# A change to a kernel

A Trainium2 kernel in raw Bass. Each change is traced through the code before it is run; then its result is given, and at the end why.

## The inputs

From the reference program:

~~~python
D_MODEL = 1024
BATCH = 1
SEQ = 512
DEPTH = 1
NORM_EPS = 1e-6
RW_HEADS = 8
RW_HEAD_DIM = 64
RW_WIDTH = RW_HEADS * RW_HEAD_DIM
DECAY_LORA = 64
AAA_LORA = 64
GATE_LORA = 160
RW_GN_EPS = 64e-5
RW_SHIFT_WIDTH = 3 * RW_WIDTH + DECAY_LORA + AAA_LORA + GATE_LORA
MLA_HEADS = 8
QK_NOPE = 64
QK_ROPE = 32
V_DIM = 64
Q_LORA = 384
KV_LORA = 256
ROPE_BASE = 10000.0
Q_BLOCK = 128
ATTN_SCALE = 1.0 / math.sqrt(QK_NOPE + QK_ROPE)
IN_WIDTH = RW_SHIFT_WIDTH + Q_LORA + KV_LORA + QK_ROPE + 2 * D_MODEL
PEER_HEADS = 8
N_KEYS = 128
N_EXPERTS = N_KEYS * N_KEYS
PEER_TOPK = 16
D_QUERY = 256
TOKEN_BLOCK = 128
kernel_name = "hybrid_rwkv7_mla_peer_block"
~~~

The reference program's inputs, by name, type and shape:

~~~text
x: float32 [1, 512, 1024]
positions: int32 [1, 512]
norm1_w: float32 [1024]
w_in: float32 [1024, 4544]
rw_mu: float32 [1824]
rw_w0: float32 [512]
rw_w2: float32 [64, 512]
rw_a0: float32 [512]
rw_a2: float32 [64, 512]
rw_g2: float32 [160, 512]
rw_k_k: float32 [512]
rw_k_a: float32 [512]
rw_r_k: float32 [8, 64]
rw_ln_w: float32 [512]
rw_ln_b: float32 [512]
rw_w_o: float32 [512, 1024]
mla_q_norm_w: float32 [384]
mla_w_uq: float32 [384, 768]
mla_kv_norm_w: float32 [256]
mla_w_ukv: float32 [256, 1024]
mla_qn_nope_w: float32 [64]
mla_qn_pe_w: float32 [32]
mla_kn_nope_w: float32 [64]
mla_kn_pe_w: float32 [32]
mla_w_o: float32 [512, 1024]
w_out: float32 [1024, 1024]
norm2_w: float32 [1024]
peer_w_query: float32 [1024, 2048]
peer_sub_keys: float32 [8, 2, 128, 128]
peer_u: float32 [16384, 1024]
peer_v: float32 [16384, 1024]
~~~

## The kernel

This version passes the check below. Parts that the changes do not touch are left out, as marked.

~~~python
from contextlib import ExitStack
import numpy as np
import concourse.bass as bass
from concourse import mybir
F32 = mybir.dt.float32
F16 = mybir.dt.float16
I32 = mybir.dt.int32
U32 = mybir.dt.uint32
ALU = mybir.AluOpType
ACT = mybir.ActivationFunctionType
AX = mybir.AxisListType
P = 128
T = 512
D = 1024
KT = D // P
# ... lines 16 to 18 left out
C = 64
NCH = T // C
NPR = NCH * RT
HALF = [slice(0, 64), slice(64, 128)]
GN_EPS = 64e-5
Q_LORA, KV_LORA, ROPE = 384, 256, 32
HEADS, NOPE, QK = 8, 64, 96
TT = T // P
PH, NK, TOPK = 8, 128, 16
# ... lines 28 to 31 left out
Q_COL = 1824
KV_COL = Q_COL + Q_LORA
KPE_COL = KV_COL + KV_LORA
# ... lines 35 to 46 left out
CONST_AT = {name: (sum(c for _, c in CONSTS[:n]), cols) for n, (name, cols) in enumerate(CONSTS)}
NCONST = sum(c for _, c in CONSTS)
def constant_array():
    a = np.zeros((P, NCONST), np.float32)
    def put(name, m):
        at, cols = CONST_AT[name]
        a[:m.shape[0], at:at + cols] = m
# ... lines 54 to 77 left out
    def link(ins):
        n[0] += 1
        ins.then_inc(sem, 1)
        eng.wait_ge(sem, n[0])
    return link
def diagonal(bd, e, other=False):
# ... lines 84 to 94 stand in the diff
        if n >= 4:
            sp.wait_ge(self.lo_ready, n - 3)
        m = columns.shape[-1]
        sp.dma_start(self.raw[n % 4][:, :, 0:m], columns).then_inc(self.ld[n % 4], 16)
    def split_hi(self, act, n, m=P):
        act.wait_ge(self.ld[n % 4], 16 * (n // 4 + 1))
        if n >= 4:
            act.wait_ge(self.done, n - 3)
        act.activation(self.hi[:, n % 4, :, 0:m], self.raw[n % 4][:, :, 0:m], ACT.Copy, scale=SCALE).then_inc(self.hi_ready, 1)
    def split_lo(self, dve, n, m=P):
# ... lines 105 to 120 stand in the diff
        self.stored = [k.sem(f"gates_stored{s}") for s in range(4)]
        self.ready = k.sem("gates_ready")
    def place(self, split, first, out_kb):
        self.split, self.first, self.out = split, first, self.k.view(out_kb, [4, T])
    def tile(self, m):
        return self.first + m
    def columns(self, m):
        col = (GA_COL, GB_COL)[m % 2] + m // 2 * P
        return self.w_in[:, :, col:col + P]
    def finish(self, act, m, bank):
        act.wait_ge(self.split.done, self.tile(m) + 1)
        if m >= 4:
            act.wait_ge(self.stored[m % 4], m // 4 * 16)
        act.activation(self.out[:, m % 4], self.k.ps[:, bank], ACT.Sigmoid, scale=1 / SCALE).then_inc(self.ready, 1)
        act.wait_ge(self.ready, m + 1)
        act.dma_start(self.store_to[m], self.out[:, m % 4]).then_inc(self.stored[m % 4], 16)
def phase_norm_and_rwkv_in(nc, k, io):
    x = k.view(64, [KT, T])
    sq = k.view(80, [KT, T])
    ring = [k.view(96 + 4 * s, [KT, P]) for s in range(4)]
    raw = [k.view(112 + 3 * s, [T + 1]) for s in range(2)]
# ... lines 142 to 144 left out
    x_hi, x_lo = k.xn_parts
    w_in = io["w_in"].rearrange("(k p) n -> p k n", p=P)
    NB = 3
    with nc.Block() as block:
        x_ld = [k.sem(f"x_ld{n}") for n in range(KT)]
        small_ld, sq_ready, ss_done, rt_ready, rstd_ready = map(k.sem, ("small_ld", "sq_ready", "ss_done", "rt_ready", "rstd_ready"))
        w = Split(k, "w_in", ring, 124, x_hi, x_lo)
        proj_done = w.done
# ... lines 153 to 155 left out
        def _(sp):
            for n in range(KT):
                sp.dma_start(x[:, n], io["xT"][n * P:(n + 1) * P, :]).then_inc(x_ld[n], 16)
                if n == 0:
                    sp.dma_start(k.consts[:, :], io["consts"]).then_inc(small_ld, 16)
                    sp.dma_start(k.vecs[:, :], io["vecs"]).then_inc(small_ld, 16)
            for n, (col, m) in enumerate(RW_COLS):
                w.load(sp, n, w_in[:, :, col:col + m])
        @block.scalar
        def _(act):
# ... lines 166 to 168 left out
            for n in range(2):
                w.split_hi(act, n)
# ... lines 171 to 173 left out
            for n in range(KT):
                act.wait_ge(xn_ready, n + 1)
                act.activation(x_hi[:, n], xn[:, n], ACT.Copy).then_inc(hi_ready, 1)
            for n, (_, m) in enumerate(RW_COLS):
                if n + 2 < len(RW_COLS):
                    w.split_hi(act, n + 2, RW_COLS[n + 2][1])
# ... lines 180 to 183 left out
                act.activation(raw[n % 2][0:m, 1:T + 1], k.ps[0:m, 1 + n % NB], ACT.Copy, scale=1 / SCALE).then_inc(raw_ready, 1)
        @block.vector
        def _(dve):
            dve.memset(raw[0][:, 0:1], 0.0).then_inc(pad_ready, 1)
            dve.memset(raw[1][:, 0:1], 0.0).then_inc(pad_ready, 1)
# ... lines 189 to 191 left out
            for n in range(2):
                w.split_lo(dve, n)
# ... lines 194 to 199 left out
            for n in range(KT):
                dve.wait_ge(hi_ready, n + 1)
                dve.tensor_tensor(x_lo[:, n], xn[:, n], x_hi[:, n], ALU.subtract).then_inc(lo_ready, 1)
            for n, (_, m) in enumerate(RW_COLS):
                if n + 2 < len(RW_COLS):
                    w.split_lo(dve, n + 2, RW_COLS[n + 2][1])
# ... lines 206 to 208 left out
                prev, cur = raw[n % 2][0:m, 0:T], raw[n % 2][0:m, 1:T + 1]
# ... lines 210 to 214 left out
        def _(pe):
            pe.wait_ge(small_ld, 32)
            for n in range(KT):
                pe.wait_ge(sq_ready, n + 1)
                last = pe.matmul(k.ps[:, 0], k.const("ones"), sq[:, n], start=n == 0, stop=n == KT - 1)
            last.then_inc(ss_done, 1)
            for n, (_, m) in enumerate(RW_COLS):
                if n >= NB:
                    pe.wait_ge(raw_ready, n - NB + 1)
                w.products(pe, n, k.ps[0:m, 1 + n % NB], m, x_ready=None if n else (hi_ready, lo_ready))
def phase_rwkv_prepare(nc, k, io):
# ... lines 226 to 235 left out
    ps = k.ps
    gates = k.gates = Gates(k, io)
    with nc.Block() as block:
        w = Split(k, "w_gates", [k.view(64 + 4 * s, [KT, P]) for s in range(4)], 88, *k.xn_parts)
        gates.place(w, 0, 80)
# ... lines 241 to 248 left out
        def _(sp):
            sp.dma_start(w2a2[0:64], io["rw_w2"]).then_inc(lora_ld, 16)
            sp.dma_start(w2a2[64:128], io["rw_a2"]).then_inc(lora_ld, 16)
            sp.dma_start(g2a, io["rw_g2"][0:P, :]).then_inc(lora_ld, 16)
            sp.dma_start(g2b[0:32], io["rw_g2"][P:160, :]).then_inc(lora_ld, 16)
            for m in range(GATES_IN_PREPARE):
                w.load(sp, m, gates.columns(m))
        @block.scalar
        def _(act):
# ... lines 258 to 260 left out
            for m in range(GATES_IN_PREPARE):
                w.split_hi(act, m)
# ... lines 263 to 281 left out
            for m in range(GATES_IN_PREPARE):
                gates.finish(act, m, m)
# ... lines 284 to 287 left out
        def _(pool):
            pool.wait_ge(w.done, GATES_IN_PREPARE)
            for bd in (kt_bd, at_bd, bt_bd):
                if bd is bt_bd:
                    for m in range(GATES_IN_PREPARE):
                        pool.wait_ge(gates.stored[m], 16)
                for e in range(2):
                    pool.memset(diagonal(bd, e, other=True), 0.0)
        @block.vector
        def _(dve):
# ... lines 298 to 303 left out
            for m in range(GATES_IN_PREPARE):
                w.split_lo(dve, m)
# ... lines 306 to 329 left out
            for m in range(GATES_IN_PREPARE):
                dve.wait_ge(gates.stored[m], 16)
# ... lines 332 to 338 left out
        def _(pe):
# ... lines 340 to 355 left out
            for m in range(GATES_IN_PREPARE):
                pe.wait_ge(g_ready, m + 1)
                w.products(pe, m, ps[:, m])
            for j in range(RT):
                pe.wait_ge(rk_ready, j + 1)
                pe.wait_ge(gates.ready, GATES_IN_PREPARE)
                pe.matmul(ps[:, j], k.const("head_ones"), a[:, j], start=True, stop=True).then_inc(rk_done, 1)
def phase_delta_rule(nc, k, io):
# ... lines 364 to 366 left out
    at_bd, bt_bd, kt_bd, v_bd, AabT_bd, Bt_bd = (k.view(64 + 16 * n, [NPR, P]) for n in range(6))
    ArbT, y, KV = k.view(160, [NPR, C]), k.view(168, [RT, T]), k.view(176, [NPR, C])
    GR = 4
    GP = NPR // GR
    AakT_bd, Kt_bd, Vt_bd = (k.view(184 + 4 * n, [GP, P]) for n in range(3))
    Vt, ArkT = k.view(48, [GP, C]), k.view(50, [GP, C])
# ... lines 373 to 378 stand in the diff
    def mask(name, rows, n):
        m = k.const(name)[rows]
        return m.unsqueeze(1).to_broadcast([m.shape[0], n, C])
    def group(x, g):
        return x[:, g * GP:(g + 1) * GP]
    def bank(n, rows=slice(0, P), cols=GP * C):
        return ps[rows, n, 0:cols].rearrange("p (n t) -> p n t", t=C)
    def wide_product(pe, out, stationary, moving, n, q, last=RT - 1, stop=True):
# ... lines 387 to 396 left out
    units = [(name, by, g) for g in range(GR) for name, by in KINDS]
    def done(by, name, g):
        return sum(b == by for _, b, _ in units[:units.index((name, by, g)) + 1])
    LV = len(LEVELS) - 1
    NX = LV * GR
    with nc.Block() as block:
        zero_ready, zero2_ready, v_ready, product_done, dve_out, act_out = map(
            k.sem, ("zero_ready", "zero2_ready", "v_ready", "product_done", "dve_out", "act_out"))
        first_in, first_ready, first_bd, first_done, first_out = map(k.sem, ("first_in", "first_ready", "first_bd", "first_done", "first_out"))
        x_done, x_out, xb_out, t_done, t_out, tt_done, tt_out, tb_out = map(
# ... lines 407 to 412 stand in the diff
                for e in range(2):
                    last = pool.memset(diagonal(bd, e, other=True), 0.0)
                last.then_inc(zero_ready, 1)
            pool.wait_ge(v_ready, 1)
            for bd in (ST_bd, SA_bd):
                for e in range(2):
                    last = pool.memset(diagonal(bd, e, other=True), 0.0)
            last.then_inc(zero_ready, 1)
        @block.tensor
        def _(pe):
            transposed = {"V": v_bd, "K": kt_bd, "B": bt_bd}
            inner = {"RV": (AakT_bd, Vt), "KV": (Kt_bd, Vt), "YV": (Vt_bd, ArkT)}
            for u, (name, _, g) in enumerate(units):
                if u >= 8:
                    before = units[u - 8]
                    pe.wait_ge(dve_out if before[1] == "dve" else act_out, done(before[1], before[0], before[2]))
# ... lines 429 to 431 left out
                if name == "RV":
                    pe.wait_ge(dve_out, done("dve", "k1", g))
                    pe.wait_ge(act_out, done("act", "V", g))
                    pe.wait_ge(zero2_ready, 1)
                if name == "KV":
                    pe.wait_ge(act_out, done("act", "K", g))
                if name == "YV":
                    pe.wait_ge(dve_out, done("dve", "k1", g))
# ... lines 440 to 451 left out
            pe.wait_ge(act_out, done("act", "YV", GR - 1))
            pe.wait_ge(dve_out, done("dve", "RV", GR - 1))
            for g in range(GR):
# ... lines 455 to 459 left out
            for n in range(NX + 2):
                if n < NX:
                    g = n % GR
                    if n < GR:
                        pe.wait_ge(first_out, GR)
                    else:
                        pe.wait_ge(t_out, n - GR + 1)
                    if n >= 2:
                        pe.wait_ge(x_out, n - 1)
                    group_products(pe, n % 2, AabT_bd, Tm, g * GP).then_inc(x_done, 1)
                m = n - 1
                if 0 <= m < NX - GR:
                    g = m % GR
                    pe.wait_ge(x_out, m + 1)
                    if m >= GR:
                        pe.wait_ge(tb_out, m - GR + 1)
                    if m >= 2:
                        pe.wait_ge(t_out, m - 1)
                    group_products(pe, 2 + m % 2, TmT_bd, X, g * GP).then_inc(t_done, 1)
                m = n - 2
                if m >= 0:
                    g = m % GR
                    pe.wait_ge(xb_out, m + 1)
                    if m >= GR:
                        pe.wait_ge(tt_out, m - GR + 1)
                    if m >= 2:
# ... lines 486 to 506 stand in the diff
                if c >= 2:
                    pe.wait_ge(y_out, c - 1)
                for j in range(RT):
                    last = wide_product(pe, 6 + c % 2, SA_bd[:, j], ArbT, c * RT + j, j, stop=not c)
# ... lines 511 to 516 stand in the diff
                last = act.activation(diagonal(v_bd, e), by_chunk(v[HALF[e]]), ACT.Copy)
            last.then_inc(v_ready, 1)
            act.wait_ge(v_ready, 1)
            act.wait_ge(zero2_ready, 1)
            for u, (name, by, g) in enumerate(units):
                if by != "act":
                    continue
# ... lines 524 to 539 left out
            for g in range(GR):
# ... lines 541 to 544 left out
            for g in range(GR):
                act.wait_ge(first_done, g + 1)
                act.activation(group(Tm, g), bank(g), ACT.Copy).then_inc(first_out, 1)
            for n in range(NX + 2):
                if n < NX:
                    act.wait_ge(x_out, n + 1)
                    if n >= GR:
                        act.wait_ge(tt_done, n - GR + 1)
                    for e in range(2):
                        last = act.activation(diagonal(group(X_bd, n % GR), e), group(X, n % GR)[HALF[e]], ACT.Copy)
                    last.then_inc(xb_out, 1)
                m = n - 2
                if m >= 0:
                    act.wait_ge(tt_out, m + 1)
# ... lines 559 to 565 stand in the diff
                for e in range(2):
                    last = act.activation(diagonal(SA_bd, e), SA[HALF[e]], ACT.Copy)
                last.then_inc(sab_out, 1)
                if c < NCH - 1:
                    act.wait_ge(s_out, c + 1)
                    act.wait_ge(y_done, c + 1)
                    for e in range(2):
                        last = act.activation(diagonal(ST_bd, e), ST[HALF[e]], ACT.Copy)
                    last.then_inc(stb_out, 1)
        @block.vector
        def _(dve):
            for bd in (AakT_bd, Kt_bd, Vt_bd):
                for e in range(2):
                    last = dve.memset(diagonal(bd, e, other=True), 0.0)
            last.then_inc(zero2_ready, 1)
            dve.wait_ge(v_ready, 1)
            for u, (name, by, g) in enumerate(units):
                if by != "dve":
                    continue
# ... lines 585 to 598 left out
            dve.wait_ge(dve_out, done("dve", "RV", GR - 1))
            for g in range(GR):
# ... lines 601 to 603 left out
            for g in range(GR):
                dve.wait_ge(first_in, g + 1)
                dve.tensor_tensor(group(TmT, g), group(TmT, g), mask("fold", slice(0, P), GP), ALU.add).then_inc(first_ready, 1)
            for n in range(NX + 2):
                if n < NX:
                    dve.wait_ge(x_done, n + 1)
                    if n >= GR:
                        dve.wait_ge(t_done, min(n - GR + 1, NX - GR))
                        dve.wait_ge(xb_out, n - GR + 1)
                    dve.tensor_tensor(group(X, n % GR), bank(n % 2), mask(f"level{LEVELS[n // GR + 1]}", slice(0, P), GP),
                                      ALU.mult).then_inc(x_out, 1)
                m = n - 1
                if 0 <= m < NX - GR:
                    dve.wait_ge(t_done, m + 1)
                    if m >= GR:
                        dve.wait_ge(t_out, m - GR + 1)
                    dve.tensor_tensor(group(Tm, m % GR), group(Tm, m % GR), bank(2 + m % 2), ALU.add).then_inc(t_out, 1)
                m = n - 2
                if m >= 0:
                    dve.wait_ge(tt_done, m + 1)
                    if m >= GR:
                        dve.wait_ge(tb_out, m - GR + 1)
                        dve.wait_ge(tt_out, m - GR + 1)
# ... lines 627 to 632 stand in the diff
                    dve.wait_ge(r_done, c)
                    dve.tensor_tensor(R, bank(0, cols=RT * C), RV[:, now], ALU.add).then_inc(r_out, 1)
                dve.wait_ge(sa_done, c + 1)
                if c:
                    dve.wait_ge(s_done, c)
                    dve.wait_ge(sab_out, c)
                dve.tensor_copy(SA, bank(1, cols=RT * C)).then_inc(sa_out, 1)
                if c < NCH - 1:
# ... lines 641 to 644 left out
                    dve.tensor_tensor(tmp, bank(2, cols=RT * C), W if c else KV[:, now], ALU.add).then_inc(s_in, 1)
# ... lines 646 to 653 left out
                dve.tensor_tensor(own, own, bank(6 + c % 2, cols=RT * C), ALU.add).then_inc(y_out, 1)
# ... lines 655 to 657 left out
    ps = k.ps
# ... lines 659 to 661 left out
    def _(pe):
        for j in range(RT):
            pe.matmul(ps[:, j], k.const("head_ones"), y[:, j], start=True, stop=True).then_inc(mean_done, 1)
        for j in range(RT):
            pe.wait_ge(dev2_ready, j + 1)
            pe.matmul(ps[:, 4 + j], k.const("head_ones"), sq[:, j], start=True, stop=True).then_inc(var_done, 1)
    @block.scalar
    def _(act):
        for j in range(RT):
            act.wait_ge(dev_ready, j + 1)
            act.activation(sq[:, j], d[:, j], ACT.Square).then_inc(dev2_ready, 1)
        for j in range(RT):
            act.wait_ge(var_done, j + 1)
            act.activation(s[:, j], ps[:, 4 + j], ACT.Sqrt, scale=1.0 / 64, bias=k.eps[:, 1:2]).then_inc(sd_ready, 1)
    @block.vector
    def _(dve):
        link = chained(dve, gn_chain)
        for j in range(RT):
            dve.wait_ge(mean_done, j + 1)
            dve.scalar_tensor_tensor(d[:, j], ps[:, j], -1.0 / 64, y[:, j], ALU.mult, ALU.add).then_inc(dev_ready, 1)
        early_vector(dve)
        dve.wait_ge(sd_ready, RT)
        dve.wait_ge(dev_ready, RT)
        link(dve.reciprocal(s[:, :], s[:, :]))
        link(dve.tensor_tensor(d[:, :], d[:, :], s[:, :], ALU.mult))
        for j in range(RT):
            last = dve.tensor_scalar(d[:, j], d[:, j], k.vec("rw_ln_w", j), k.vec("rw_ln_b", j), ALU.mult, ALU.add)
        link(last)
        link(dve.tensor_tensor(d[:, :], d[:, :], bonus[:, :], ALU.add))
        link(dve.tensor_tensor(yg[:, :], d[:, :], g[:, :], ALU.mult))
    return dev_ready, sd_ready
def phase_rwkv_out_and_mla_project(nc, k, io):
# ... lines 694 to 700 left out
    hsq, hsd = k.view(136, [2, T]), k.view(140, [2, T])
    pos, ang, turns, red = k.view(144, [T], I32), k.view(146, [T]), k.view(148, [T]), k.view(150, [T])
    w_in = io["w_in"].rearrange("(k p) n -> p k n", p=P)
    cols = [(Q_COL + n * P, P) for n in range(5)] + [(KPE_COL, ROPE)]
    rope = slice(NOPE, QK)
    items = [("k", 0)] + [("q", h) for h in range(HEADS)] + [("k", h) for h in range(1, HEADS)]
# ... lines 707 to 713 stand in the diff
    C3 = float(TWO_PI - C1 - C2)
    MAGIC = 1.5 * 2 ** 23
# ... lines 716 to 722 stand in the diff
            k.sem, ("up_ld", "pos_ld", "down_ready", "dsq_ready", "dss_done", "dsd_ready", "down_normed"))
        ang_ready, sin_ready, cos_in, head_done, head_ready, hsq_ready, hss_done, hsd_ready, head_normed = map(
            k.sem, ("ang_ready", "sin_ready", "cos_in", "head_done", "head_ready", "hsq_ready", "hss_done", "hsd_ready", "head_normed"))
        swap_done, roped_ready, mla_chain, v_done, v_ready, kpe_copied = map(
            k.sem, ("swap_done", "roped_ready", "mla_chain", "v_done", "v_ready", "kpe_copied"))
        @block.sync
        def _(sp):
            sp.dma_start(pos[0:QK], io["positions"].to_broadcast([QK, T])).then_inc(pos_ld, 16)
            for n, (col, m) in enumerate(cols):
                w.load(sp, n, w_in[:, :, col:col + m])
# ... lines 733 to 739 stand in the diff
            pe.wait_ge(dev_ready, RT)
            pe.wait_ge(sd_ready, RT)
            for n in range(5):
                w.products(pe, n, ps[:, n])
            for n in range(5):
                pe.wait_ge(dsq_ready, n + 1)
# ... lines 746 to 749 left out
            def main(i):
# ... lines 751 to 760 left out
                else:
                    if h == 0:
                        w.products(pe, 5, out[rope], ROPE)
# ... lines 764 to 779 left out
                          start=True, stop=True).then_inc(swap_done, 1)
            pe.wait_ge(dsd_ready, 2)
            for i in range(18):
                if i < 16:
                    main(i)
                if 1 <= i <= 16:
                    squares(i - 1)
# ... lines 787 to 793 stand in the diff
            for t in range(TT):
                if t >= 2:
                    pe.wait_ge(v_ready, t - 1)
                else:
                    pe.wait_ge(gates.ready, 2 * KT)
                for f in range(2):
                    last = pe.matmul(ps[:, 6 + t % 2], down[:, 3 + f, t * P:(t + 1) * P],
# ... lines 801 to 803 left out
        def _(act):
            for n in range(4):
                w.split_hi(act, n, m_of[n])
            for n in range(5):
                act.wait_ge(w.done, n + 1)
                act.activation(sq[:, n], ps[:, n], ACT.Square, scale=1 / SCALE).then_inc(dsq_ready, 1)
                act.activation(down[:, n], ps[:, n], ACT.Copy, scale=1 / SCALE).then_inc(down_ready, 1)
                if n < 4:
                    w.split_hi(act, n + 4, m_of[n + 4])
# ... lines 813 to 820 left out
            for i in range(17):
# ... lines 822 to 831 left out
                    for at, scale in parts:
                        last = act.activation((Q if kind == "q" else K)[at, h], ps[at, i % 2], ACT.Copy, scale=scale)
                    last.then_inc(head_ready, 1)
                if i:
                    m = rows[i - 1]
                    act.wait_ge(hss_done, i)
                    if i >= 3:
# ... lines 839 to 845 stand in the diff
                act.wait_ge(gates.stored[s], 2 * KT // 4 * 16)
            for t in range(TT):
                act.wait_ge(v_done, t + 1)
                act.activation(V[:, t], ps[:, 6 + t % 2], ACT.Copy).then_inc(v_ready, 1)
        @block.vector
        def _(dve):
            link = chained(dve, mla_chain)
            for n in range(4, 6):
                w.split_lo(dve, n, m_of[n])
# ... lines 855 to 868 left out
            for n in range(6, 8):
                w.split_lo(dve, n)
# ... lines 871 to 887 left out
            for i in range(17):
# ... lines 889 to 899 left out
                if len(cols) + 2 + i < len(m_of):
                    w.split_lo(dve, len(cols) + 2 + i)
        @block.gpsimd
        def _(pool):
            pool.wait_ge(roped_ready, len(roped))
            for h in range(1, HEADS):
                pool.tensor_copy(K[rope, h], K[rope, 0]).then_inc(kpe_copied, 1)
def phase_attention_and_merge(nc, k, io):
# ... lines 908 to 915 left out
    gates = k.view(152, [2 * KT, T])
    ring = [k.view(at_kb, [KT, P]) for at_kb in (184, 188, 192, 80)]
# ... lines 918 to 920 left out
    PER = len(units) // KT
    ps = k.ps
    with nc.Block() as block:
# ... lines 924 to 930 left out
        def _(sp):
            sp.dma_start(w_a, part(io["rw_w_o"])).then_inc(w_a_ld, 16)
            sp.dma_start(gates, io["gate_acts"].rearrange("m p t -> p m t")).then_inc(gates_ld, 16)
            sp.dma_start(w_b, part(io["mla_w_o"])).then_inc(w_b_ld, 16)
            for n in range(KT):
                if n == 4:
                    sp.dma_start(hT, io["xT"].rearrange("(k p) n -> p k n", p=P)).then_inc(x_ld, 16)
                if n >= 4:
                    sp.wait_ge(h_done, n - 3)
                sp.dma_start(ring[n % 4], w_out[:, :, n * P:(n + 1) * P]).then_inc(ring_ld[n % 4], 16)
        @block.tensor
        def _(pe):
# ... lines 943 to 975 left out
            for u in range(len(units) + 2):
# ... lines 977 to 980 left out
                if u < len(units):
                    if u == 0:
                        pe.wait_ge(w_a_ld, 16)
                    branch(u // PER, u % PER, w_a, yg)
# ... lines 985 to 1001 left out
        def _(dve):
# ... lines 1003 to 1024 left out
            for u in range(len(units) + 1):
# ... lines 1026 to 1030 left out
                if u >= PER and u % PER == 0:
                    n = u // PER - 1
                    dve.wait_ge(gates_ld, 16)
                    dve.wait_ge(branch_done, n + 1)
                    dve.tensor_tensor(mixed[:, n], gates[:, 2 * n], ps[:, 6 + n % 2], ALU.mult).then_inc(part_ready, 1)
            def add(n):
                dve.wait_ge(part_ready, KT + n + 1)
                dve.tensor_tensor(mixed[:, n], mixed[:, n], gates[:, 2 * n + 1], ALU.add).then_inc(mixed_ready, 1)
            for n in range(KT):
                dve.wait_ge(branch_done, KT + n + 1)
                g = gates[:, 2 * n + 1]
# ... lines 1042 to 1080 left out
def route_scores(block, k, io):
    hT, hn, h_hi, h_lo = k.view(32, [KT, T]), k.view(0, [KT, T]), k.view(16, [KT, T], F16), k.view(24, [KT, T], F16)
    ring = [k.view(48 + 4 * s, [KT, P]) for s in range(4)]
# ... lines 1084 to 1090 left out
    ps = k.ps
    query = Split(k, "w_q", ring, 152, h_hi, h_lo)
    subk_ld, ss_done, rt_ready, rstd_ready, hn_ready, hi_ready, lo_ready = map(
        k.sem, ("subk_ld", "ss_done", "rt_ready", "rstd_ready", "hn_ready", "hi_ready", "lo_ready"))
    q_done = query.done
    q_out, sc_done, sc_out, top_step = map(k.sem, ("q_out", "sc_done", "sc_out", "top_step"))
    @block.sync
    def _(sp):
        sp.dma_start(subk, io["sub_keysT"]).then_inc(subk_ld, 16)
        for n in range(2 * PH):
            query.load(sp, n, w_q[:, :, n * P:(n + 1) * P])
    @block.tensor
    def _(pe):
        pe.matmul(ps[:, 0], k.const("ones"), total, start=True, stop=True).then_inc(ss_done, 1)
        def scores(n):
            pe.wait_ge(q_out, n + 1)
            if n >= 2:
                pe.wait_ge(sc_out, n - 1)
            for t in range(TT):
                last = pe.matmul(ps[:, 3 + n % 2, t * P:(t + 1) * P], qT[:, n % 2, t * P:(t + 1) * P], subk[:, n],
                                 start=True, stop=True)
            last.then_inc(sc_done, 1)
        pe.wait_ge(subk_ld, 16)
        for n in range(2 * PH):
            if n >= 2:
                pe.wait_ge(q_out, n - 1)
            query.products(pe, n, ps[:, 1 + n % 2], x_ready=None if n else (hi_ready, lo_ready))
            if n:
                scores(n - 1)
        scores(2 * PH - 1)
    @block.scalar
    def _(act):
        act.wait_ge(ss_done, 1)
        act.activation(rstd, ps[:, 0], ACT.Sqrt, scale=1.0 / D, bias=k.eps[:, 0:1]).then_inc(rt_ready, 1)
        query.split_hi(act, 0)
        query.split_hi(act, 1)
# ... lines 1127 to 1132 left out
        for n in range(2 * PH):
            if n + 2 < 2 * PH:
                query.split_hi(act, n + 2)
# ... lines 1136 to 1143 left out
    def _(dve):
# ... lines 1145 to 1149 left out
        for n in range(KT):
            dve.wait_ge(hi_ready, n + 1)
            dve.tensor_tensor(h_lo[:, n], hn[:, n], h_hi[:, n], ALU.subtract).then_inc(lo_ready, 1)
            if n in (0, 4):
                query.split_lo(dve, n // 4)
        steps = 0
        for n in range(2 * PH):
            if n + 2 < 2 * PH:
                query.split_lo(dve, n + 2)
# ... lines 1159 to 1173 left out
class Ahead:
    def __init__(self, k, io):
        self.k, self.uT, self.acts = k, io["uT"], io["acts"]
        self.hn, self.h_hi, self.h_lo = k.view(0, [KT, T]), k.view(16, [KT, T], F16), k.view(24, [KT, T], F16)
        self.hi, self.lo = k.view(180, [4, KT, P], F16), k.view(188, [4, KT, P], F16)
        self.hi_ready, self.lo_ready = k.sem("ahead_hi_ready"), k.sem("ahead_lo_ready")
        self.u = [k.view(120 + 4 * s, [KT, P]) for s in range(4)]
        self.out = k.view(152, [4, T])
        self.u_ld = [k.sem(f"ahead_u_ld{s}") for s in range(4)]
        self.stored = [k.sem(f"ahead_stored{s}") for s in range(4)]
        self.done, self.ready = k.sem("ahead_done"), k.sem("ahead_ready")
    def load(self, eng, m, s):
        eng.dma_start(self.u[s], self.uT[bass.ds(m, 1)].rearrange("i p f e -> (i p) f e")).then_inc(self.u_ld[s], 16)
    def split_hi(self, act, m, s, fours):
        act.wait_ge(self.u_ld[s], (fours + 1) * 16)
        act.wait_ge(self.done, m - 3)
        act.activation(self.hi[:, s], self.u[s], ACT.Copy, scale=SCALE).then_inc(self.hi_ready, 1)
    def split_lo(self, dve, m, s, fours):
        dve.wait_ge(self.hi_ready, m - AHEAD_PICKS + 1)
        dve.scalar_tensor_tensor(self.lo[:, s], self.u[s], SCALE, self.hi[:, s], ALU.mult, ALU.subtract).then_inc(self.lo_ready, 1)
    def products(self, pe, m, s, fours, features, split=False):
        if features[0] == 0:
            if split:
                pe.wait_ge(self.lo_ready, m - AHEAD_PICKS + 1)
            else:
                pe.wait_ge(self.u_ld[s], (fours + 1) * 16)
            if not isinstance(m, int) or m >= 2:
                pe.wait_ge(self.ready, m - 1)
        parts = [(self.hi[:, s], self.h_hi), (self.hi[:, s], self.h_lo), (self.lo[:, s], self.h_hi)] if split else \
            [(self.u[s], self.hn)]
        for f in features:
            for n, (u, x) in enumerate(parts):
                last = pe.matmul(self.k.ps[:, 6 + s % 2], u[:, f], x[:, f], start=f == 0 and n == 0,
                                 stop=f == KT - 1 and n == len(parts) - 1)
        if features[-1] == KT - 1:
            last.then_inc(self.done, 1)
    def finish(self, act, m, s, fours, split=False):
        act.wait_ge(self.done, m + 1)
        self.load(act, m + 4, s)
        if not isinstance(m, int) or m >= 4:
            act.wait_ge(self.stored[s], fours * 16)
        act.activation(self.out[:, s], self.k.ps[:, 6 + s % 2], ACT.Gelu,
                       scale=1 / SCALE if split else 1.0).then_inc(self.ready, 1)
        act.wait_ge(self.ready, m + 1)
        act.dma_start(self.acts[bass.ds(m, 1)].rearrange("i p t -> (i p) t"), self.out[:, s]).then_inc(self.stored[s], 16)
def route_picks(block, k, io):
# ... lines 1220 to 1229 left out
    ps = k.ps
# ... lines 1231 to 1235 left out
    def tiles(first, end, do, eng):
        for m in range(first, end):
            do(eng, m, m % 4, m // 4)
    def whole(pe, m, s, fours):
        ahead.products(pe, m, s, fours, range(KT))
    @block.sync
    def _(sp):
        for m in range(4):
            ahead.load(sp, m, m)
    @block.tensor
    def _(pe):
        for t in range(TT):
            tiles(until[t], until[t + 1], whole, pe)
            pe.wait_ge(picked_ready, t + 1)
            for n in range(3):
                last = pe.matmul(ps[:, n, t * P:(t + 1) * P], picked[:, n], k.const("ident"), start=True, stop=True)
            last.then_inc(turn_done, 1)
        tiles(AHEAD_PICKS - LATE, AHEAD_PICKS, whole, pe)
    @block.scalar
    def _(act):
        for t in range(TT):
            early = (until[t] + until[t + 1]) // 2
            tiles(until[t], early, ahead.finish, act)
            act.wait_ge(gate_in, t + 1)
            act.activation(picked[:, 2], picked[:, 2], ACT.Exp).then_inc(gate_exp, 1)
            tiles(early, until[t + 1], ahead.finish, act)
        act.wait_ge(turn_done, TT)
        for n in range(3):
            act.activation(picksT[:, n], ps[:, n], ACT.Copy).then_inc(turn_out, 1)
        ahead.split_hi(act, AHEAD_PICKS, 0, AHEAD_PICKS // 4)
        tiles(AHEAD_PICKS - LATE, AHEAD_PICKS, ahead.finish, act)
    @block.vector
    def _(dve):
        link = chained(dve, step)
        for t in range(TT):
            pair = top[:, t].rearrange("p (h s) a -> p s h a", s=2)
            first, second = pair[:, 0], pair[:, 1]
            link(dve.tensor_copy(keyf[:, :, :], top_i[:, t]))
            link(dve.tensor_tensor(cand.rearrange("p h (a b) -> p h a b", a=TOPK),
                                   first.unsqueeze(3).to_broadcast([P, PH, TOPK, TOPK]),
# ... lines 1276 to 1300 left out
            gates = picked[:, 2].rearrange("p (h a) -> p h a", h=PH)
            link(dve.tensor_reduce(gsum, gates, AX.X, ALU.add))
            link(dve.reciprocal(gsum, gsum))
            dve.tensor_tensor(gates, gates, gsum.unsqueeze(2).to_broadcast([P, PH, TOPK]), ALU.mult).then_inc(picked_ready, 1)
# ... lines 1305 to 1310 left out
def gate_matrix(block, k, io, turn_out):
    key1, key2, gate = (k.picksT[:, n] for n in range(3))
    SL, FEW = 16, 8
    iota, one_j, gated_hi, gated_lo = (k.view(kb, [n, NK], F16) for kb, n in ((168, 1), (48, SL), (52, SL), (160, SL)))
    high16, exact, high, low, ratio = k.view(170, [T], F16), *(k.view(kb, [T]) for kb in (172, 174, 176, 178))
    stage = [k.view(56 + 32 * s, [NK, STAGE]) for s in range(2)]
    Gd = io["gates"]
    ps = k.ps
    hot_ready, low_ready, dve_low_ready, g_done, staged, parts_step = map(
        k.sem, ("hot_ready", "low_ready", "dve_low_ready", "g_done", "staged", "parts_step"))
    stored = k.gates_stored = [k.sem(f"stored{s}") for s in range(2)]
# ... lines 1322 to 1337 left out
    def _(dve):
# ... lines 1339 to 1347 left out
        ahead.split_lo(dve, *ahead_tile(0, 0))
        def body(it):
            for t in range(0, 2 * STAGE, FEW):
# ... lines 1351 to 1366 left out
                if t % EVERY == 0:
                    ahead.split_lo(dve, *ahead_tile(it, t + EVERY))
        rounds(dve, body)
    @block.tensor
    def _(pe):
        def body(it):
            for t in range(2 * STAGE):
                if t % 4 == 0:
                    before = it * (2 * STAGE // 4) + t // 4 - BANKS + 1
                    if not isinstance(it, int) or before > 0:
                        pe.wait_ge(staged, before)
                if low_by_vector(t):
                    pe.wait_ge(dve_low_ready, it * (2 * STAGE // FEW // 4) + t // FEW // 4 + 1)
                else:
                    pe.wait_ge(low_ready, it * (2 * STAGE * 3 // 4) + t - t // (4 * FEW) * FEW + 1)
                out = ps[:, t // 4 % BANKS, t % 4 * P:(t % 4 + 1) * P]
                pe.matmul(out, one_j[:, t % SL], gated_hi[:, t % SL], start=True, stop=False)
                pe.matmul(out, one_j[:, t % SL], gated_lo[:, t % SL], start=False, stop=True).then_inc(g_done, 1)
                if t % FEW == FEW - 1:
                    part = t // FEW % 2
                    ahead.products(pe, *ahead_tile(it, t), range(part * KT // 2, (part + 1) * KT // 2), split=True)
        rounds(pe, body)
    @block.scalar
    def _(act):
        act.wait_ge(parts_step, 7)
        FOURS = 2 * STAGE // 4
        def low(it, q):
            if q * 4 % EVERY == 0:
                ahead.split_hi(act, *ahead_tile(it, 4 * q + EVERY))
# ... lines 1396 to 1399 left out
        def stage_four(it, q):
            s, at = divmod(4 * q, STAGE)
            if at == 0:
                wait(act, stored[s], it * 16)
# ... lines 1404 to 1407 left out
            if (4 * q + 4) % EVERY == 0:
                ahead.finish(act, *ahead_tile(it, 4 * q), split=True)
# ... lines 1410 to 1420 left out
    def _(sp):
        def body(it):
            for s in range(2):
                sp.wait_ge(staged, it * (2 * STAGE // 4) + (s + 1) * (STAGE // 4))
                sp.dma_start(Gd[bass.ds(it * 2 + s, 1)].rearrange("s j i t -> (s j) i t"), stage[s]).then_inc(stored[s], 16)
        rounds(sp, body)
# ... lines 1427 to 1432 left out
def phase_experts(nc, k, io):
    h_hi, h_lo, y = k.view(16, [KT, T], F16), k.view(24, [KT, T], F16), k.view(32, [KT, T])
    u_raw, v_raw = k.view(120, [4, KT, P]), k.view(64, [4, D])
    u_hi, u_lo = k.view(48, [4, KT, P], F16), k.view(188, [4, KT, P], F16)
    v_hi, v_lo = k.view(0, [8, D], F16), k.view(172, [8, D], F16)
    a_hi, a_lo = k.view(80, [8, T], F16), k.view(136, [8, T], F16)
# ... lines 1439 to 1441 left out
    uT, v, Gd = io["uT"], io["peer_v"].rearrange("(i j) d -> i j d", j=NK), io["gates"]
    out = io["outT"].rearrange("(k p) t -> p k t", p=P)
    ps = k.ps
    N = NK
    with nc.Block() as block:
# ... lines 1447 to 1452 left out
        act_done, out_done, y_added, stored = map(k.sem, ("act_done", "out_done", "y_added", "stored"))
# ... lines 1454 to 1456 left out
        def steps(eng, step):
            def eights(first, end, own):
# ... lines 1459 to 1461 left out
                eight(first)
                with eng.Fori(first + 1, end - 1) as it:
                    eight(it)
                eight(end - 1)
# ... lines 1466 to 1469 left out
        def tile_of(n, end=N):
            return not isinstance(n, int) or n < end
        @block.sync
        def _(sp):
            def step(it, r, n, own):
                if tile_of(n):
# ... lines 1476 to 1487 left out
                    if isinstance(n, int) and n == 0:
                        sp.wait_ge(k.gates_stored[1], 16 * T // (2 * STAGE))
                        for s in range(4):
                            sp.wait_ge(k.ahead.stored[s], 16 * NAHEAD // 4)
# ... lines 1492 to 1494 left out
            for d in range(KT):
                sp.wait_ge(y_added, (N // GROUP - 1) * KT + d + 1)
                sp.dma_start(out[:, d], y[:, d]).then_inc(stored, 16)
            sp.wait_ge(stored, 16 * KT)
# ... lines 1499 to 1582 left out
def laid_out(inputs):
# ... lines 1584 to 1590 left out
    columns = []
    for name, rows, tiles in VECS:
# ... lines 1593 to 1595 left out
        columns.append(padded)
    out = {"xT": get("x")[0].T, "positions": get("positions"), "vecs": np.concatenate(columns, axis=1),
# ... lines 1598 to 1604 left out
def build(nc, io, upto=99, dbg=None):
    with ExitStack() as ctx:
        k = Kit()
        arena = ctx.enter_context(nc.sbuf_tensor("arena", [P, ARENA_KB * 256], F32))
# ... lines 1609 to 1611 left out
        k.chunk_decay = ctx.enter_context(nc.sbuf_tensor("chunk_decay", [P, RT, NCH], F32))
        k.ps = ctx.enter_context(nc.psum_tensor("ps", [P, 8, 512], F32))
        io = dict(io, gates=nc.dram_tensor("gates", (T // STAGE, NK, NK, STAGE), F32, kind="Internal").ap(),
                  gate_acts=nc.dram_tensor("gate_acts", (2 * KT, P, T), F32, kind="Internal").ap(),
                  acts=nc.dram_tensor("acts", (NAHEAD, P, T), F32, kind="Internal").ap())
        def view(at_kb, shape, dtype=F32):
            words = int(np.prod(shape)) * mybir.dt.size(dtype) // 4
            a = arena[:, at_kb * 256:at_kb * 256 + words]
            if dtype != F32:
                a = a.bitcast(dtype)
            if len(shape) > 1:
                names = "abcd"[:len(shape)]
                a = a.rearrange(f"p ({' '.join(names)}) -> p {' '.join(names)}", **dict(zip(names[1:], shape[1:])))
            return a
        k.view = view
        k.top, k.top_i = view(136, [TT, 2 * PH, TOPK]), view(140, [TT, 2 * PH, TOPK], U32)
        k.picksT = view(144, [3, T])
        k.xn_parts = view(0, [KT, T], F16), view(8, [KT, T], F16)
# ... lines 1630 to 1650 left out
def kernel(**inputs):
# ... lines 1652 to 1655 left out
    for name, a in laid_out(inputs).items():
        arrays[f"in_{name}_dram"] = a
        io[name] = nc.dram_tensor(f"in_{name}_dram", a.shape, mybir.dt.from_np(a.dtype), kind="ExternalInput").ap()
    io["outT"] = nc.dram_tensor("out_0_dram", (D, T), F32, kind="ExternalOutput").ap()
# ... lines 1660 to 1662 left out
~~~

## The check

Each version is built for the chip and then run in the instruction-level simulator with its race detector on. The run must end, and the outputs must be finite and agree with the reference within bounds. A version can fail by a data race, a semaphore race, a deadlock, NaN or inf, wrong values, a read of memory that it has not written, or a refusal by the build. The simulator fills memory that was never written with NaN and refuses most reads of bytes that still belong to an earlier tile.

## Change 1, to the kernel above

~~~diff
--- before.py
+++ after.py
@@ -84,11 +84,11 @@
     return bd[HALF[e], :, HALF[1 - e if other else e]]
 def by_chunk(x):
     return x.rearrange("p j (c t) -> p c j t", t=C)
-GATES_IN_PREPARE = 4
+GATES_IN_PREPARE, GATES_IN_DELTA = 4, 4
 class Split:
-    def __init__(self, k, name, raw, parts_kb, x_hi, x_lo):
+    def __init__(self, k, name, raw, parts_kb, x_hi, x_lo, lo_kb=None):
         self.k, self.raw, self.x_hi, self.x_lo = k, raw, x_hi, x_lo
-        self.hi, self.lo = k.view(parts_kb, [4, KT, P], F16), k.view(parts_kb + 8, [4, KT, P], F16)
+        self.hi, self.lo = k.view(parts_kb, [4, KT, P], F16), k.view(lo_kb or parts_kb + 8, [4, KT, P], F16)
         self.ld = [k.sem(f"{name}_ld{s}") for s in range(4)]
         self.hi_ready, self.lo_ready, self.done = (k.sem(f"{name}_{x}") for x in ("hi_ready", "lo_ready", "done"))
     def load(self, sp, n, columns):
@@ -105,16 +105,17 @@
         dve.wait_ge(self.hi_ready, n + 1)
         dve.scalar_tensor_tensor(self.lo[:, n % 4, :, 0:m], self.raw[n % 4][:, :, 0:m], SCALE, self.hi[:, n % 4, :, 0:m],
                                  ALU.mult, ALU.subtract).then_inc(self.lo_ready, 1)
-    def products(self, pe, n, out, m=P, x_ready=None):
+    def products(self, pe, n, out, m=P, x_ready=None, features=range(KT)):
         pe.wait_ge(self.lo_ready, n + 1)
-        for f in range(KT):
+        for f in features:
             if x_ready:
                 for ready in x_ready:
                     pe.wait_ge(ready, f + 1)
             for w, x in ((self.hi, self.x_hi), (self.hi, self.x_lo), (self.lo, self.x_hi)):
                 last = pe.matmul(out, w[:, n % 4, f, 0:m], x[:, f], start=f == 0 and w is self.hi and x is self.x_hi,
                                  stop=f == KT - 1 and w is self.lo)
-        last.then_inc(self.done, 1)
+        if features[-1] == KT - 1:
+            last.then_inc(self.done, 1)
 class Gates:
     def __init__(self, k, io):
         self.k, self.w_in, self.store_to = k, io["w_in"].rearrange("(k p) n -> p k n", p=P), io["gate_acts"]
@@ -373,6 +374,7 @@
     Tm, TmT, X, X_bd, TmT_bd = k.view(80, [NPR, C]), k.view(88, [NPR, C]), k.view(32, [NPR, C]), kt_bd, v_bd
     ST, W, R, SA, tmp = (k.view(at_kb, [RT, C]) for at_kb in (48, 49, 50, 51, 184))
     ST_bd, SA_bd = k.view(52, [RT, P]), k.view(54, [RT, P])
+    gates, PIECES = k.gates, GATES_IN_DELTA * KT // NCH
     ps = k.ps
     fold = k.const("fold")
     fold_wide = k.consts[:, CONST_AT["fold"][0]:CONST_AT["fold"][0] + 2 * C]
@@ -407,6 +409,13 @@
             k.sem, ("x_done", "x_out", "xb_out", "t_done", "t_out", "tt_done", "tt_out", "tb_out"))
         r_done, r_out, sa_done, sa_out, sab_out, s_done, s_in, s_out, stb_out, w_out, y_done, y_out = map(
             k.sem, ("r_done", "r_out", "sa_done", "sa_out", "sab_out", "s_done", "s_in", "s_out", "stb_out", "w_out", "y_done", "y_out"))
+        w = Split(k, "w_gates", [k.view(96 + 4 * s, [KT, P]) for s in range(4)], 80, *k.xn_parts, lo_kb=32)
+        gates.place(w, -GATES_IN_PREPARE, 188)
+        @block.sync
+        def _(sp):
+            sp.wait_ge(tt_done, NX)
+            for n in range(GATES_IN_DELTA):
+                w.load(sp, n, gates.columns(GATES_IN_PREPARE + n))
         @block.gpsimd
         def _(pool):
             for bd in (v_bd, Bt_bd, AabT_bd):
@@ -486,21 +495,29 @@
                         pe.wait_ge(tt_out, m - 1)
                     group_products(pe, 4 + m % 2, X_bd, TmT, g * GP).then_inc(tt_done, 1)
             pe.wait_ge(tb_out, NX)
+            def gate_piece(c, n):
+                n += (c - 1) * PER
+                if c and n < GATES_IN_DELTA * KT:
+                    w.products(pe, n // KT, ps[:, 3 + n // KT % 3], features=range(n % KT, n % KT + 1))
+            PER = -(-GATES_IN_DELTA * KT // (NCH - 1))
             for c in range(NCH):
                 if c:
                     pe.wait_ge(s_out, c)
                     for j in range(RT):
                         last = wide_product(pe, 0, at_bd[:, c * RT + j], ST, j, j)
                     last.then_inc(r_done, 1)
+                    gate_piece(c, 0)
                     pe.wait_ge(r_out, c)
                 for j in range(RT):
                     last = wide_product(pe, 1, TmT_bd[:, c * RT + j], R if c else RV, j, j)
                 last.then_inc(sa_done, 1)
+                gate_piece(c, 1)
                 pe.wait_ge(sa_out, c + 1)
                 if c < NCH - 1:
                     for j in range(RT):
                         last = wide_product(pe, 2, Bt_bd[:, c * RT + j], SA, j, j)
                     last.then_inc(s_done, 1)
+                gate_piece(c, 2)
                 pe.wait_ge(sab_out, c + 1)
                 if c:
                     pe.wait_ge(stb_out, c)
@@ -511,6 +528,8 @@
                     if c:
                         last = pe.matmul(bank(6 + c % 2)[:, j], ST_bd[:, j], rt_[:, j, c * C:(c + 1) * C], start=False, stop=True)
                 last.then_inc(y_done, 1)
+                for n in range(3, PER):
+                    gate_piece(c, n)
         @block.scalar
         def _(act):
             for e in range(2):
@@ -559,7 +578,16 @@
                     for e in range(2):
                         last = act.activation(diagonal(group(TmT_bd, m % GR), e), group(TmT, m % GR)[HALF[e]], ACT.Copy)
                     last.then_inc(tb_out, 1)
+            act.wait_ge(t_out, NX - GR)
+            act.wait_ge(t_done, NX - GR)
+            act.wait_ge(x_done, NX)
+            for n in range(GATES_IN_DELTA):
+                w.split_hi(act, n)
+            def finish(first, end):
+                for n in range(first, end):
+                    gates.finish(act, GATES_IN_PREPARE + n, 3 + n % 3)
             for c in range(NCH):
+                finish(max(c - 1, 0) // 2, c // 2)
                 act.wait_ge(sa_out, c + 1)
                 if c:
                     act.wait_ge(y_done, c)
@@ -627,6 +655,10 @@
                     else:
                         dve.wait_ge(first_ready, m + 1)
                     dve.tensor_tensor(group(TmT, m % GR), group(TmT, m % GR), bank(4 + m % 2), ALU.add).then_inc(tt_out, 1)
+            dve.wait_ge(t_done, NX - GR)
+            dve.wait_ge(xb_out, NX)
+            for n in range(GATES_IN_DELTA):
+                w.split_lo(dve, n)
             for c in range(NCH):
                 now = slice(c * RT, (c + 1) * RT)
                 if c:
@@ -707,7 +739,8 @@
     rows = [QK if kind == "q" or h == 0 else NOPE for kind, h in items]
     roped = [i for i in range(16) if rows[i] == QK]
     ps = k.ps
-    G_MLA = 2 * KT - GATES_IN_PREPARE
+    BEFORE = GATES_IN_PREPARE + GATES_IN_DELTA
+    G_MLA = 2 * KT - BEFORE
     TWO_PI = 2 * np.pi
     C1 = 6.28125
     C2 = float(np.float32(np.round((TWO_PI - C1) * 2 ** 20) / 2 ** 20))
@@ -716,7 +749,7 @@
     gates = k.gates
     with nc.Block() as block:
         w = Split(k, "mla_w", [k.view(176 + 4 * s, [KT, P]) for s in range(4)], 32, *k.xn_parts)
-        gates.place(w, len(cols) - GATES_IN_PREPARE, 152)
+        gates.place(w, len(cols) - BEFORE, 152)
         m_of = [m for _, m in cols] + [P] * G_MLA
         dev_ready, sd_ready = rwkv_out(block, k, io, lambda dve: [w.split_lo(dve, n) for n in range(4)])
         up_ld, pos_ld, down_ready, dsq_ready, dss_done, dsd_ready, down_normed = map(
@@ -733,7 +766,7 @@
                 if n == 3:
                     sp.dma_start(w_uq, io["mla_w_uq"].rearrange("(k p) n -> p k n", p=P)).then_inc(up_ld, 16)
                     sp.dma_start(w_ukv, io["mla_w_ukv"].rearrange("(k p) n -> p k n", p=P)).then_inc(up_ld, 16)
-            for m in range(GATES_IN_PREPARE, 2 * KT):
+            for m in range(BEFORE, 2 * KT):
                 w.load(sp, gates.tile(m), gates.columns(m))
         @block.tensor
         def _(pe):
@@ -787,7 +820,7 @@
                 if i >= 2 and i - 2 in roped:
                     swap(i - 2)
                 if i < G_MLA:
-                    m = GATES_IN_PREPARE + i
+                    m = BEFORE + i
                     if i >= 2:
                         pe.wait_ge(gates.ready, m - 1)
                     w.products(pe, gates.tile(m), ps[:, 6 + i % 2])
@@ -839,7 +872,7 @@
                         act.wait_ge(head_normed, i - 2)
                     act.activation(hsd[0:m, (i - 1) % 2], ps[0:m, 2 + (i - 1) % 2], ACT.Sqrt, bias=k.eps[0:m, 0:1]).then_inc(hsd_ready, 1)
                 if 1 <= i <= G_MLA:
-                    gates.finish(act, GATES_IN_PREPARE + i - 1, 6 + (i - 1) % 2)
+                    gates.finish(act, BEFORE + i - 1, 6 + (i - 1) % 2)
                 if len(cols) + 2 + i < len(m_of):
                     w.split_hi(act, len(cols) + 2 + i)
             for s in range(4):
~~~

### Trace

1. The diff, in order.
- `GATES_IN_DELTA = 4`. `Split` gains `lo_kb`. `products` gains `features`, and `done` is incremented only on the last feature.
- Delta phase: `PIECES`, which no printed line uses. A new `Split` has raw at 96..112 KB, hi at 80..88 and lo at 32..40. `gates.place(w, -4, 188)` puts the four output slots at 188..196. A sync stream loads four gate columns after `tt_done >= NX`.
- PE: `gate_piece` writes banks 3, 4, 5 and 3 between the steps of the chunk loop.
- ACT: three waits, four `split_hi`, and `finish(max(c - 1, 0) // 2, c // 2)` at the head of each trip.
- DVE: two waits and four `split_lo`.
- MLA phase: `BEFORE = 8` replaces 4, so `G_MLA = 8` and the gates run over 8..15.

2. Does the raw ring at 96..112 overwrite live data? It covers `X_bd` (`kt_bd`). PE reads it last in `group_products(pe, 4 + m % 2, X_bd, TmT, g * GP).then_inc(tt_done, 1)`, m = 0..NX-1, and sync waits for `tt_done` NX. The matmul's own increment fires on completion, and the earlier readers of `kt_bd` precede it on PE. This closes.

3. Does hi at 80..88 overwrite `Tm`? PE reads `Tm` in the x products, and ACT waits `x_done, NX`. DVE updates it for m < NX-GR, and ACT waits `t_out, NX - GR`. Lo at 32..40 covers `X`: PE reads it up to `t_done` NX-GR and ACT up to `xb_out` NX, and DVE waits for both. `TmT_bd` (112..128), which the chunk loop reads, is outside every new view. `tmp` is [4, 64] fp32, 1 KB at 184..185, below the output slots at 188.

4. Piece counts. `PER = -(-32 // 7) = 5`. Trip c covers pieces 5(c-1) to 5(c-1)+4: c=1 gives 0..4, c=2 gives 5..9, c=4 gives 15..19, c=5 gives 20..24, and c=7 gives 30..34, of which 30 and 31 pass the test `n < 32`. Gates complete at pieces 7 (c=2, third call), 15 (c=4, first), 23 (c=5, fourth) and 31 (c=7, second). `done` therefore reaches 4.

5. Banks. The chunk loop uses 0, 1, 2 and 6 + c % 2. Banks 4 and 5 were last read by DVE's tt additions; ACT's `tb_out` copies follow `tt_out`, and PE waits `tb_out, NX`. Bank 3's last t reader precedes DVE's `split_lo`, whose `lo_ready` PE waits for after DVE has been through `t_out`; ACT's wait for all of `t_out` before `split_hi` confirms that order. Each open accumulation has a bank of its own, so `start` on f=0 clears no other open group.

6. Does gate 3 overwrite bank 3 before gate 0 is read? Its first piece, 24, is issued at c=5 as offset 4, after `pe.wait_ge(sab_out, 6)`. ACT read gate 0 at c=2, before producing `sab_out` 3. That wait orders the two.

7. Can ACT's wait at c=2 lock with PE? `finish(0, 1)` waits `done >= 1`. PE's third call at c=2 follows waits on `s_out` 2, `r_out` 2 and `sa_out` 3. DVE needs only `sab_out` 2 for its third SA copy. PE issues piece 7 before it waits for `sab_out` 3. No cycle forms here. At c=4, piece 15 is the first call. At c=6, piece 23 is already past.

8. ACT's calls by hand: c=0 (0,0), c=1 (0,0), c=2 (0,1), c=3 (1,1), c=4 (1,2), c=5 (2,2), c=6 (2,3), c=7 (3,3). The union is n = 0, 1, 2. Does a later line finish n = 3? The printed ACT body ends with `last.then_inc(stb_out, 1)` and is followed directly by `@block.vector`; the diff adds nothing there. Gate m=7 is computed by PE but never activated or stored.

9. Values on leaving the delta phase. `gates.ready` is one semaphore made in `Gates.__init__`: 4 from prepare plus 3 gives 7. `stored[0..2]` reach 32 and `stored[3]` stays at 16.

10. Does the MLA phase absorb this? `for m in range(BEFORE, 2 * KT)` loads gates 8..15 only. At i=1 ACT calls `gates.finish(act, 8, 6)`. Its `split.done` target is tile(8)+1 = 8-2+1... with first = 6-8 = -2, tile 6, so 7. PE supplies that: six column products and gate tile 6. `stored[0] >= 32` is met by gates 0 and 4. The Sigmoid raises `ready` from 7 to 8. Then `act.wait_ge(self.ready, m + 1)` asks for 9. ACT is the only incrementer, through later `finish` calls behind this wait. ACT stops for ever. PE's `pe.wait_ge(gates.ready, m - 1)` at i=2, m=10 also asks for 9 and stops.

11. Remaining place: the delta stores. Slots 188..190 and 190..192 are read by the ACT-queue DMAs of gates 4 and 5. The MLA ring puts raw[3] at 188..192, and its load n=3 has no wait on `stored`. The Trainium skill's page on DMA says that a completion semaphore's full count is what shows that a DMA has finished. No printed line waits for `stored[0]` or `stored[1]` at 32 before that load. The stores begin in trips 2 and 4, far ahead of it; whether the block's exit orders them is not printed. This is a possible race.

12. MLA's `split_lo`/`split_hi` counts follow `m_of`, 6 + 8 = 14 entries, which matches tiles 6..13. Reuse of the name "w_gates" matches existing reuse such as "ss_done" in two phases.

13. Weighing. The missing fourth `finish` leaves `gates.ready` one short, and ACT's wait for 9 cannot be met on any schedule. The unawaited stores are a weaker, earlier candidate that depends on unprinted block behaviour. The forecast is a hang in the MLA phase, with a data race as the alternative.

Verdict before the run: it deadlocks (chance of passing: 2 in 100).

### Result

The version failed with a data race.

~~~text
RaceCondition: Single-core race (core 0)
WRITE(arena) without proper synchronization with prior op READ(arena) that updates rwkv_prepare_gates_stored0 to 32, but this WRITE only waited on rwkv_prepare_gates_stored0 >= 16. Both are SDMA packets (numbered per (queue, engine) ring, over the whole run, in the order their producers registered them): prior is packets on HWDGE queue of Activation (qActDynamicHW) engines 0,1,2,3,4,5,6,7,8,9,10,11,12,13,14,15 (#4 on engine 0); current is packets on HWDGE queue of SP (qSPDynamicHW) engines 0,1,2,3,4,5,6,7,8,9,10,11,12,13,14,15 (#41 on engine 0): different DMA queues, and nothing but a waited s [cut]
Prior Instruction I-2655 : ACT DMACopy wait:S[rwkv_prepare_gates_ready]>=5 out=[dt.float32@gate_acts_set+262144:[[512, 128], [1, 512]]] in=[dt.float32@arena_set+48128:[[50176, 128], [1, 512]]] queue=qActDynamicHW mode=Copy oob_is_err=True cce_op=AluOpType.bypass single_packet=False ant_dge_precooked=True  update:S[rwkv_prepare_gates_stored0]+=16
Current Instruction I-3222 :  SP DMACopy out=[dt.float32@arena_set+48128:[[50176, 128], [128, 8], [1, 128]]] in=[dt.float32@in_w_in_dram_set+2208:[[4544, 128], [581632, 8], [1, 128]]] queue=qSPDynamicHW mode=Copy oob_is_err=True cce_op=AluOpType.bypass single_packet=False ant_dge_precooked=True  update:S[rwkv_out_and_mla_project_mla_w_ld3]+=16
~~~

## Trying a fix

Step 11 found this: stored0's increment to 32 belongs to gate 4's store reading word 48128, 188 KB; the mla_w_ld3 load overwrites it having waited only for 16. The message is cut. All four slots need full-count waits; steps 8 to 10's missing fourth `finish` needs mending too.

~~~diff
--- before.py
+++ after.py
@@ -86,4 +86,5 @@
     return x.rearrange("p j (c t) -> p c j t", t=C)
 GATES_IN_PREPARE, GATES_IN_DELTA = 4, 4
+BEFORE_MLA = GATES_IN_PREPARE + GATES_IN_DELTA
 class Split:
     def __init__(self, k, name, raw, parts_kb, x_hi, x_lo, lo_kb=None):
@@ -601,4 +602,7 @@
                         last = act.activation(diagonal(ST_bd, e), ST[HALF[e]], ACT.Copy)
                     last.then_inc(stb_out, 1)
+            finish((NCH - 2) // 2, GATES_IN_DELTA)
+            for s in range(4):
+                act.wait_ge(gates.stored[s], BEFORE_MLA // 4 * 16)
         @block.vector
         def _(dve):
~~~

After the loop `finish(3, 4)` handles gate 7, so `gates.ready` leaves at 8 and every `stored` reaches 32 before ACT ends the block. PE reaches `done` 4 without needing ACT's new steps, so the waits can be met. The MLA targets of 9 and 32 then fit. The ordering of the next block's SP load relies on block exit, as the waits after the MLA gates already do; an overlap in left-out lines is the remaining risk. Chance of passing: 88 in 100.

The patched version passed the check.

The pass confirms that the two additions together suffice; neither was tested alone, and the patched version was not run on a chip. The patch cures the overwrite and keeps all four gates, but block exit now waits for the stores. "All four slots need full-count waits" is too wide: in printed lines MLA's `raw[3]` reaches slots 0 and 1, and slots 2 and 3 are next written by attention's `ring` at 192, after MLA's own `stored` waits.

## Why change 1 failed

The deciding rule is in the Trainium skill's page on DMA: nothing orders DMAs across the ACT and SP queues except a waited completion semaphore. Before the change the slots at 80 KB were protected by prepare's waits on `gates.stored[m], 16`, and delta issued no gate stores of its own.

The trace's second fault has its own rule: a wait for a count needs that many increments from work that does not stand behind the wait.

A chip has the same unordered overwrite: a late store would send weights in place of gate values. How often, with the stores issued trips earlier, is not run.

The trace in hindsight. Step 11 found the pair, with the right addresses and missing waits, then left it at "whether the block's exit orders them is not printed. This is a possible race." Step 13 called it "weaker" and forecast a hang.

The printed code pointed to the answer. Prepare waits `gates.stored[m], 16` before reusing the slots at 80 KB, MLA's ACT stream waits on every `gates.stored[s]` before its last copies into `V`, and the experts phase waits for `gates_stored` and `ahead.stored` from earlier blocks. The kernel thus orders its stores by their own semaphores, across blocks too. Delta had no such wait after its last stores. The lines of the block's exit are not printed, but the two runs together bear out that it carries an engine's finished waits into the next block and does not wait for an ACT-queue store still in flight.

The order was also readable: load n = 3 stands near the head of MLA's SP stream with no wait before it, while the hang of step 10 needs ACT's first MLA `finish`. The checker objects to a missing order, so the trips between the two accesses did not weaken the case.

The arithmetic of steps 8 to 10 stands on a recount, but that hang was not run. The patched version does not have it, since `finish((NCH - 2) // 2, GATES_IN_DELTA)` supplies the missing gate.

To carry over. When a change moves DMA stores into an earlier phase, check that the next writer of each source slot, a load on another queue included, is ordered after a wait for that slot's store semaphore at its new full count. Then rank a missing wait by where its second access is issued, before any later hang.
